# First block, layer entry: scratch for the normalised stream and the attention rotary moved from SBUF to PSUM banks 4 and 7

A Trainium2 kernel in raw Bass, reviewed for correctness before it was run.

## The reference

~~~python
import jax, jax.numpy as jnp
from jax import lax
import numpy as np
import math
D_MODEL = 1024
BATCH = 1
SEQ = 512
DEPTH = 2
HEAD_DIM = 64
N_Q_HEADS = 8
N_KV_HEADS = 2
GQA_GROUP = N_Q_HEADS // N_KV_HEADS
WINDOW = 128
ROPE_THETA = 10000.0
RET_HEADS = 4
RET_QK_DIM = 128
RET_V_DIM = 2 * RET_QK_DIM
RET_CHUNK = 128
RET_THETA = 10000.0
D_FF = 4 * D_MODEL
EPS = 1e-6
ATT_Q = N_Q_HEADS * HEAD_DIM
ATT_KV = N_KV_HEADS * HEAD_DIM
RET_QK = RET_HEADS * RET_QK_DIM
RET_V = RET_HEADS * RET_V_DIM
SPLIT_SIZES = (ATT_Q, ATT_KV, ATT_KV, RET_QK, RET_QK, RET_V, RET_V, D_MODEL, D_MODEL)
W_IN = sum(SPLIT_SIZES)
SPLIT_POINTS = tuple(int(v) for v in np.cumsum(SPLIT_SIZES)[:-1])
def rmsnorm(x, g):
    xf = x.astype(jnp.float32)
    y = xf * lax.rsqrt(jnp.mean(xf * xf, axis=-1, keepdims=True) + EPS)
    return (y * g.astype(jnp.float32)).astype(x.dtype)
def rope_half(x, pos):
    half = x.shape[-1] // 2
    inv = ROPE_THETA ** (-jnp.arange(half, dtype=jnp.float32) / half)
    ang = pos.astype(jnp.float32)[:, None] * inv[None, :]
    cos = jnp.cos(ang)[None, :, None, :]
    sin = jnp.sin(ang)[None, :, None, :]
    xf = x.astype(jnp.float32)
    x1, x2 = xf[..., :half], xf[..., half:]
    return jnp.concatenate([x1 * cos - x2 * sin, x2 * cos + x1 * sin], axis=-1).astype(x.dtype)
def rotate_every_two(x):
    x1, x2 = x[..., ::2], x[..., 1::2]
    return jnp.stack([-x2, x1], axis=-1).reshape(x.shape)
def retention_rotation(x, pos):
    dk = x.shape[-1]
    theta = 1.0 / (RET_THETA ** jnp.linspace(0.0, 1.0, dk // 2, dtype=jnp.float32))
    theta = jnp.repeat(theta, 2)
    ang = pos.astype(jnp.float32)[:, None] * theta[None, :]
    cos = jnp.cos(ang)[None, :, None, :]
    sin = jnp.sin(ang)[None, :, None, :]
    xf = x.astype(jnp.float32)
    return (xf * cos + rotate_every_two(xf) * sin).astype(x.dtype)
def sliding_window_sink_attention(q, k, v, sinks):
    B, S = q.shape[0], q.shape[1]
    C = WINDOW
    nb = S // C
    qb = q.reshape(B, nb, C, N_KV_HEADS, GQA_GROUP, HEAD_DIM)
    kb = k.reshape(B, nb, C, N_KV_HEADS, HEAD_DIM)
    vb = v.reshape(B, nb, C, N_KV_HEADS, HEAD_DIM)
    def band(t):
        prev = jnp.pad(t, ((0, 0), (1, 0), (0, 0), (0, 0), (0, 0)))[:, :-1]
        return jnp.concatenate([prev, t], axis=2)
    kk, vv = band(kb), band(vb)
    s = jnp.einsum('bnqhgd,bnkhd->bnhgqk', qb, kk).astype(jnp.float32) * (HEAD_DIM ** -0.5)
    qi = jnp.arange(C)[:, None] + C
    kj = jnp.arange(2 * C)[None, :]
    rel = qi - kj
    valid = (rel >= 0) & (rel < WINDOW)
    first = (jnp.arange(nb) > 0)[:, None, None] | (kj >= C)[None]
    mask = valid[None] & first
    s = jnp.where(mask[None, :, None, None], s, -jnp.inf)
    sink = jnp.broadcast_to(
        sinks.astype(jnp.float32).reshape(1, 1, N_KV_HEADS, GQA_GROUP, 1, 1),
        s.shape[:-1] + (1,))
    p = jax.nn.softmax(jnp.concatenate([s, sink], axis=-1), axis=-1)[..., :-1]
    o = jnp.einsum('bnhgqk,bnkhd->bnqhgd', p.astype(v.dtype), vv)
    return o.reshape(B, S, ATT_Q)
def chunkwise_retention(q, k, v):
    B, S = q.shape[0], q.shape[1]
    C = RET_CHUNK
    nc = S // C
    log_g = jnp.log(1.0 - 2.0 ** (-5.0 - jnp.arange(RET_HEADS, dtype=jnp.float32)))
    idx = jnp.arange(C, dtype=jnp.float32)
    rel = idx[:, None] - idx[None, :]
    dmask = jnp.where(rel[None] >= 0, jnp.exp(log_g[:, None, None] * jnp.maximum(rel, 0.0)[None]), 0.0)
    qc = q.astype(jnp.float32).reshape(B, nc, C, RET_HEADS, RET_QK_DIM)
    kc = k.astype(jnp.float32).reshape(B, nc, C, RET_HEADS, RET_QK_DIM)
    vc = v.astype(jnp.float32).reshape(B, nc, C, RET_HEADS, RET_V_DIM)
    s = jnp.einsum('bnihd,bnjhd->bnhij', qc, kc) * dmask[None, None]
    inner = jnp.einsum('bnhij,bnjhe->bnihe', s, vc)
    zeta = jnp.exp(log_g[None, :] * (C - 1.0 - idx)[:, None])
    kv = jnp.einsum('bnjhd,bnjhe->nbhde', kc, vc * zeta[None, None, :, :, None])
    g_chunk = jnp.exp(log_g * C)[None, :, None, None]
    def step(R, kv_n):
        return R * g_chunk + kv_n, R
    R0 = jnp.zeros((B, RET_HEADS, RET_QK_DIM, RET_V_DIM), jnp.float32)
    _, R_prev = lax.scan(step, R0, kv)
    xi = jnp.exp(log_g[None, :] * (idx + 1.0)[:, None])
    cross = jnp.einsum('bnihd,nbhde->bnihe', qc, R_prev) * xi[None, None, :, :, None]
    return (inner + cross).reshape(B, S, RET_HEADS, RET_V_DIM)
def hybrid_layer(x, g_mix, w_in, sinks, w_a, w_b, w_out, g_mlp, w_up, w_down):
    B, S, _ = x.shape
    pos = jnp.arange(S)
    h = rmsnorm(x, g_mix)
    z = h @ w_in
    aq, ak, av, rq, rk, rv, rg, ga, gb = jnp.split(z, SPLIT_POINTS, axis=-1)
    aq = rope_half(aq.reshape(B, S, N_Q_HEADS, HEAD_DIM), pos)
    ak = rope_half(ak.reshape(B, S, N_KV_HEADS, HEAD_DIM), pos)
    av = av.reshape(B, S, N_KV_HEADS, HEAD_DIM)
    ya = sliding_window_sink_attention(aq, ak, av, sinks) @ w_a
    rq = retention_rotation(rq.reshape(B, S, RET_HEADS, RET_QK_DIM), pos)
    rk = retention_rotation(rk.reshape(B, S, RET_HEADS, RET_QK_DIM), pos) * (RET_QK_DIM ** -0.5)
    rv = rv.reshape(B, S, RET_HEADS, RET_V_DIM)
    r = chunkwise_retention(rq, rk, rv)
    r = r * lax.rsqrt(jnp.mean(r * r, axis=-1, keepdims=True) + EPS)
    r = r.reshape(B, S, RET_V) * jax.nn.silu(rg.astype(jnp.float32))
    yb = r.astype(x.dtype) @ w_b
    mixed = jax.nn.sigmoid(ga) * ya + jax.nn.sigmoid(gb) * yb
    x = x + mixed @ w_out
    h2 = rmsnorm(x, g_mlp)
    x = x + jnp.square(jax.nn.relu(h2 @ w_up)) @ w_down
    return x
def first_inputs(seed: int = 0) -> dict:
    key = jax.random.key(seed)
    ks = jax.random.split(key, 12)
    f32 = jnp.float32
    def nrm(k, shape, fan_in):
        return jax.random.normal(k, shape, f32) * (fan_in ** -0.5)
    return {
        "x": jax.random.normal(ks[0], (BATCH, SEQ, D_MODEL), f32),
        "g_mix": 1.0 + 0.05 * jax.random.normal(ks[1], (DEPTH, D_MODEL), f32),
        "w_in": nrm(ks[2], (DEPTH, D_MODEL, W_IN), D_MODEL),
        "sinks": 0.5 * jax.random.normal(ks[3], (DEPTH, N_Q_HEADS), f32),
        "w_a": nrm(ks[4], (DEPTH, ATT_Q, D_MODEL), ATT_Q),
        "w_b": nrm(ks[5], (DEPTH, RET_V, D_MODEL), RET_V),
        "w_out": nrm(ks[6], (DEPTH, D_MODEL, D_MODEL), D_MODEL),
        "g_mlp": 1.0 + 0.05 * jax.random.normal(ks[7], (DEPTH, D_MODEL), f32),
        "w_up": nrm(ks[8], (DEPTH, D_MODEL, D_FF), D_MODEL),
        "w_down": nrm(ks[9], (DEPTH, D_FF, D_MODEL), D_FF),
        "g_final": 1.0 + 0.05 * jax.random.normal(ks[10], (D_MODEL,), f32),
    }
def first_block(x, g_mix, w_in, sinks, w_a, w_b, w_out, g_mlp, w_up, w_down, g_final):
    for l in range(DEPTH):
        x = hybrid_layer(x, g_mix[l], w_in[l], sinks[l], w_a[l], w_b[l], w_out[l],
                         g_mlp[l], w_up[l], w_down[l])
    return rmsnorm(x, g_final)
CHUNK = 64
Q_BLOCK = 128
ATT_HEADS = 8
ATT_HEAD_DIM = 64
IDX_HEADS = 8
IDX_DIM = 64
TOPK_MAX = 256
ROPE_THETA_2 = 500000.0
ROPE_FRACTION_DIV = 4
GLA_HEADS = 4
GLA_DK = 128
GLA_DV = 256
GLA_GATE_RANK = 16
GLA_TAU = 16.0
D_FF_2 = 2816
CONV_WIDTH = 3
LN_EPS = 1e-5
DN_ALPHA = (2.0 * DEPTH) ** 0.25
DN_BETA = (8.0 * DEPTH) ** -0.25
ATT_WIDTH = ATT_HEADS * ATT_HEAD_DIM
IDXQ_WIDTH = IDX_HEADS * IDX_DIM
GLA_K_WIDTH = GLA_HEADS * GLA_DK
GLA_V_WIDTH = GLA_HEADS * GLA_DV
IN_SPLITS = (ATT_WIDTH, ATT_WIDTH, ATT_WIDTH,
             IDXQ_WIDTH, IDX_DIM, IDX_HEADS,
             GLA_K_WIDTH, GLA_K_WIDTH, GLA_V_WIDTH, GLA_GATE_RANK, GLA_V_WIDTH,
             D_MODEL, D_MODEL)
IN_WIDTH = sum(IN_SPLITS)
F32 = jnp.float32
def layer_norm(x, g, b):
    xf = x.astype(F32)
    mu = jnp.mean(xf, axis=-1, keepdims=True)
    var = jnp.mean(jnp.square(xf - mu), axis=-1, keepdims=True)
    return ((xf - mu) * lax.rsqrt(var + LN_EPS) * g.astype(F32) + b.astype(F32)).astype(x.dtype)
def partial_rope(x, pos):
    dh = x.shape[-1]
    rd = dh // ROPE_FRACTION_DIV
    half = rd // 2
    inv = ROPE_THETA_2 ** (-jnp.arange(half, dtype=F32) * 2.0 / rd)
    ang = pos.astype(F32)[..., None] * inv
    cos = jnp.cos(ang)[:, :, None, :]
    sin = jnp.sin(ang)[:, :, None, :]
    xr = x[..., :rd].astype(F32)
    x1, x2 = xr[..., :half], xr[..., half:]
    rot = jnp.concatenate([x1 * cos - x2 * sin, x2 * cos + x1 * sin], axis=-1)
    return jnp.concatenate([rot.astype(x.dtype), x[..., rd:]], axis=-1)
def dsa_attention(q, k, v, q_idx, k_idx, w_idx):
    B, S, H, Dh = q.shape
    topk = min(TOPK_MAX, S // 4)
    nb = S // Q_BLOCK
    key_chunk = jnp.arange(S) // CHUNK
    k_idx32 = k_idx.astype(F32)
    def to_blocks(a):
        return jnp.moveaxis(a.reshape((B, nb, Q_BLOCK) + a.shape[2:]), 1, 0)
    def block(args):
        qb, qib, wb, start = args
        q_chunk = (start + jnp.arange(Q_BLOCK)) // CHUNK
        admissible = key_chunk[None, :] <= q_chunk[:, None]
        dots = jnp.einsum('bqhd,bsd->bqhs', qib.astype(F32), k_idx32) * (IDX_DIM ** -0.5)
        score = jnp.einsum('bqhs,bqh->bqs', jax.nn.relu(dots),
                           wb.astype(F32) * (IDX_HEADS ** -0.5))
        score = jnp.where(admissible[None], score, -jnp.inf)
        top_val, top_idx = lax.top_k(score, topk)
        valid = jnp.isfinite(top_val)
        k_sel = jax.vmap(lambda kk, ii: kk[ii])(k, top_idx)
        v_sel = jax.vmap(lambda vv, ii: vv[ii])(v, top_idx)
        logits = jnp.einsum('bqhd,bqkhd->bhqk', qb.astype(F32), k_sel.astype(F32)) * (Dh ** -0.5)
        logits = jnp.where(valid[:, None], logits, -jnp.inf)
        p = jax.nn.softmax(logits, axis=-1)
        return jnp.einsum('bhqk,bqkhd->bqhd', p, v_sel.astype(F32)).astype(q.dtype)
    starts = jnp.arange(nb) * Q_BLOCK
    out = lax.map(block, (to_blocks(q), to_blocks(q_idx), to_blocks(w_idx), starts))
    return jnp.moveaxis(out, 0, 1).reshape(B, S, H, Dh)
def gla_chunked(q, k, v, log_a):
    B, S, H, Dk = q.shape
    Dv = v.shape[-1]
    nc = S // CHUNK
    def chunks(a):
        return jnp.moveaxis(a.astype(F32).reshape((B, nc, CHUNK) + a.shape[2:]), 1, 0)
    def step(state, inp):
        qc, kc, vc, lac = inp
        cum = jnp.cumsum(lac, axis=1)
        total = cum[:, -1]
        k_dec = kc * jnp.exp(total[:, None] - cum)
        state = jnp.exp(total)[..., None] * state + jnp.einsum('bchk,bchv->bhkv', k_dec, vc)
        out = jnp.einsum('bchk,bhkv->bchv', qc, state)
        return state, out
    s0 = jnp.zeros((B, H, Dk, Dv), F32)
    _, o = lax.scan(step, s0, (chunks(q) * (Dk ** -0.5), chunks(k), chunks(v), chunks(log_a)))
    return jnp.moveaxis(o, 0, 1).reshape(B, S, H, Dv)
def hybrid_mixer(x, pos, w_in, gla_w_gate, gla_b_gate, gla_norm_g, p_attn, p_gla, w_out, b_out):
    B, S, _ = x.shape
    proj = x @ w_in
    offsets = np.cumsum(IN_SPLITS)[:-1].tolist()
    (aq, ak, av, iq, ik, iw, gq, gk, gv, g_lr, g_r, gate_a, gate_b) = jnp.split(proj, offsets, axis=-1)
    aq = partial_rope(aq.reshape(B, S, ATT_HEADS, ATT_HEAD_DIM), pos)
    ak = partial_rope(ak.reshape(B, S, ATT_HEADS, ATT_HEAD_DIM), pos)
    av = av.reshape(B, S, ATT_HEADS, ATT_HEAD_DIM)
    iq = partial_rope(iq.reshape(B, S, IDX_HEADS, IDX_DIM), pos)
    ik = partial_rope(ik[:, :, None, :], pos)[:, :, 0, :]
    ya = dsa_attention(aq, ak, av, iq, ik, iw).reshape(B, S, ATT_WIDTH) @ p_attn
    gate_logits = g_lr @ gla_w_gate + gla_b_gate
    log_a = jax.nn.log_sigmoid(gate_logits.astype(F32)) / GLA_TAU
    o = gla_chunked(gq.reshape(B, S, GLA_HEADS, GLA_DK),
                    gk.reshape(B, S, GLA_HEADS, GLA_DK),
                    gv.reshape(B, S, GLA_HEADS, GLA_DV),
                    log_a.reshape(B, S, GLA_HEADS, GLA_DK))
    mu = jnp.mean(o, axis=-1, keepdims=True)
    var = jnp.mean(jnp.square(o - mu), axis=-1, keepdims=True)
    o = (o - mu) * lax.rsqrt(var + LN_EPS) * gla_norm_g.astype(F32).reshape(GLA_HEADS, GLA_DV)
    o = o.reshape(B, S, GLA_V_WIDTH).astype(x.dtype) * jax.nn.silu(g_r)
    yb = o @ p_gla
    merged = jax.nn.sigmoid(gate_a) * ya + jax.nn.sigmoid(gate_b) * yb
    return merged @ w_out + b_out
def conv_ffn(x, w_up, conv_w, conv_b, w_down):
    u = x @ w_up
    c = u.shape[-1]
    u = lax.conv_general_dilated(u, conv_w[:, None, :], window_strides=(1,),
                                 padding=[(CONV_WIDTH - 1, 0)],
                                 dimension_numbers=('NWC', 'WIO', 'NWC'),
                                 feature_group_count=c) + conv_b
    a, b = jnp.split(u, 2, axis=-1)
    return (jax.nn.gelu(a) * b) @ w_down
def second_inputs(seed: int = 0) -> dict:
    key = jax.random.key(seed)
    ks = jax.random.split(key, 20)
    L, D = DEPTH, D_MODEL
    nrm = lambda k, shape, s: jax.random.normal(k, shape, F32) * s
    x = jax.random.normal(ks[0], (BATCH, SEQ, D), F32)
    offs = jax.random.randint(ks[1], (BATCH, 1), 0, 64) * CHUNK
    positions = (offs + jnp.arange(SEQ, dtype=jnp.int32)[None, :]).astype(jnp.int32)
    return {
        "x": x,
        "positions": positions,
        "w_in": nrm(ks[2], (L, D, IN_WIDTH), D ** -0.5),
        "gla_w_gate": nrm(ks[3], (L, GLA_GATE_RANK, GLA_K_WIDTH), GLA_GATE_RANK ** -0.5),
        "gla_b_gate": nrm(ks[4], (L, GLA_K_WIDTH), 0.1) + 1.0,
        "gla_norm_g": 1.0 + nrm(ks[5], (L, GLA_V_WIDTH), 0.02),
        "p_attn": nrm(ks[6], (L, ATT_WIDTH, D), ATT_WIDTH ** -0.5),
        "p_gla": nrm(ks[7], (L, GLA_V_WIDTH, D), GLA_V_WIDTH ** -0.5),
        "w_mix_out": nrm(ks[8], (L, D, D), DN_BETA * D ** -0.5),
        "b_mix_out": nrm(ks[9], (L, D), 0.02),
        "ln1_g": 1.0 + nrm(ks[10], (L, D), 0.02),
        "ln1_b": nrm(ks[11], (L, D), 0.02),
        "w_up": nrm(ks[12], (L, D, 2 * D_FF_2), D ** -0.5),
        "conv_w": nrm(ks[13], (L, CONV_WIDTH, 2 * D_FF_2), CONV_WIDTH ** -0.5),
        "conv_b": nrm(ks[14], (L, 2 * D_FF_2), 0.02),
        "w_down": nrm(ks[15], (L, D_FF_2, D), DN_BETA * D_FF_2 ** -0.5),
        "ln2_g": 1.0 + nrm(ks[16], (L, D), 0.02),
        "ln2_b": nrm(ks[17], (L, D), 0.02),
    }
def second_block(x, positions, w_in, gla_w_gate, gla_b_gate, gla_norm_g, p_attn, p_gla,
              w_mix_out, b_mix_out, ln1_g, ln1_b, w_up, conv_w, conv_b, w_down, ln2_g, ln2_b):
    for l in range(DEPTH):
        y = hybrid_mixer(x, positions, w_in[l], gla_w_gate[l], gla_b_gate[l], gla_norm_g[l],
                         p_attn[l], p_gla[l], w_mix_out[l], b_mix_out[l])
        x = layer_norm(DN_ALPHA * x + y, ln1_g[l], ln1_b[l])
        y = conv_ffn(x, w_up[l], conv_w[l], conv_b[l], w_down[l])
        x = layer_norm(DN_ALPHA * x + y, ln2_g[l], ln2_b[l])
    return x
def setup_inputs(seed=0):
    out = dict(first_inputs(seed))
    for name, value in second_inputs(seed + 1).items():
        if name != "x":
            out[name + "_2"] = value
    return out
def reference(
    x, g_mix, w_in, sinks, w_a, w_b, w_out, g_mlp, w_up, w_down, g_final, positions_2, w_in_2,
    gla_w_gate_2, gla_b_gate_2, gla_norm_g_2, p_attn_2, p_gla_2, w_mix_out_2, b_mix_out_2,
    ln1_g_2, ln1_b_2, w_up_2, conv_w_2, conv_b_2, w_down_2, ln2_g_2, ln2_b_2,
):
    x = first_block(
        x, g_mix, w_in, sinks, w_a, w_b, w_out, g_mlp, w_up, w_down, g_final,
    )
    return second_block(
        x, positions_2, w_in_2, gla_w_gate_2, gla_b_gate_2, gla_norm_g_2, p_attn_2, p_gla_2,
        w_mix_out_2, b_mix_out_2, ln1_g_2, ln1_b_2, w_up_2, conv_w_2, conv_b_2, w_down_2,
        ln2_g_2, ln2_b_2,
    )
_drawn_inputs = setup_inputs
def setup_inputs(seed=0):
    import zlib
    import numpy as np
    out = dict(_drawn_inputs(seed))
    spreads = {}
    factors = {'sinks': 6.766,
     'gla_b_gate_2': 4.4,
     'gla_norm_g_2': 8.0,
     'b_mix_out_2': 2.699,
     'conv_b_2': 6.002}
    for name, (base, spread) in spreads.items():
        noise = np.random.default_rng([zlib.crc32(name.encode()), seed]).standard_normal(out[name].shape)
        drawn = base * np.exp(spread * noise) if base else spread * noise
        out[name] = __import__('jax').numpy.asarray(drawn.astype(out[name].dtype))
    for name, factor in factors.items():
        out[name] = (out[name] * factor).astype(out[name].dtype)
    return out
~~~

## The kernel before

This version passed the check below.

Parts that the change does not touch are left out, as marked.

~~~python
from contextlib import ExitStack
import numpy as np
import concourse.bass as bass
from concourse import mybir
F32 = mybir.dt.float32
F32R = mybir.dt.float32r
I32 = mybir.dt.int32
ALU = mybir.AluOpType
ACT = mybir.ActivationFunctionType
AX = mybir.AxisListType.X
P = 128
D = 1024
S = 512
DEPTH = 2
KD = D // P
NB = S // P
EPS = 1e-6
LN_EPS = 1e-5
NEG = -1.0e30
TAKEN = -3.0e38
PANEL = 2048
HD = 64
WINDOW = 128
RET_HEADS, RET_QK, RET_V = 4, 128, 256
D_FF = 4 * D
FF1_GROUPS = 8
TOPK = min(256, S // 4)
GLA_HEADS, GLA_DK, GLA_DV, GLA_RANK, GLA_TAU = 4, 128, 256, 16, 16.0
D_FF2 = 2816
FF2_GROUPS = D_FF2 // (2 * P)
DN_ALPHA = (2.0 * DEPTH) ** 0.25
ROPE_ORDER = np.r_[0:16, 32:48, 16:32, 48:64]
NPA = 33 + 4 * FF1_GROUPS
NPB = 39 + 3 * FF2_GROUPS
NPANELS = DEPTH * (NPA + NPB)
CREDIT = 8
POOL_CENTRED = (4, 5, 6, 7)
# ... lines 38 to 89 left out
VA = dict(g_mix=0, g_mlp=8, sinks=16)
VB = dict(gla_g=0, b_mix=8, ln1_g=16, ln1_b=24, ln2_g=32, ln2_b=40, conv_b=48, conv_w=92, g_final=224)
VW = 232
# ... lines 93 to 107 left out
CA = dict(ident=0, ones=128, decay=512, xi=1024, zeta=1536, mask=1540)
CB = dict(ident=0, ones=128, later=384, total=512, inv=514)
CW = 1796
def _constants():
# ... lines 112 to 136 left out
    dim = np.tile(ROPE_ORDER, 2)
# ... lines 138 to 145 left out
SWAP_A = [r ^ 16 for r in range(32)]
SWAP_R = [r ^ 1 for r in range(32)]
SWAP_B = [(r + 8) % 16 if r < 16 else r for r in range(32)]
# ... lines 149 to 169 left out
def program(nc, stream, x_in, consts_in, rot_in, vec_in, wgate_in, pos_in, out, marks):
    ctx = ExitStack()
    with ctx:
        def sb(name, shape, dt=F32):
            return ctx.enter_context(nc.sbuf_tensor(name, shape, dt))
        def sem(name):
            return ctx.enter_context(nc.semaphore(name))
        X = sb("x", [P, KD, S])
        XH, XL = sb("x_hi", [P, KD, S], F32R), sb("x_lo", [P, KD, S], F32R)
        with nc.sbuf_tensor("scratch", [P, 2 * KD, S], F32) as scratch:
            YSCR = scratch
        YH, YL = sb("y_hi", [P, KD, S], F32R), sb("y_lo", [P, KD, S], F32R)
        WH, WL = sb("w_hi", [P, 2, PANEL], F32R), sb("w_lo", [P, 2, PANEL], F32R)
        RAW = sb("w_raw", [P, 2, PANEL])
        with nc.sbuf_tensor("arena", [P, 28, S], F32) as arena:
            AR = arena
        sb("arena_lower", [P, 12, S])
        OWN_H, OWN_L = {}, {}
        for p in range(2):
            OWN_H[p], OWN_L[p] = sb("own_hi%d" % p, [P, PANEL], F32R), sb("own_lo%d" % p, [P, PANEL], F32R)
        TMP = sb("tmp", [P, 4, S])
        CT = sb("ct", [P, CW])
        ROT = sb("rotary", [P, 2, S])
        VEC = sb("vec", [P, 2, VW])
        ST = sb("stats", [P, 108])
        WG = sb("w_gate", [P, S])
        PS = ctx.enter_context(nc.psum_tensor("ps", [P, 8, S], F32))
# ... lines 197 to 211 left out
        G = unit(20, 8)
        SB = unit(0, 8)
# ... lines 214 to 269 left out
                    ins = nc.gpsimd.tensor_tensor(low(c)[:, o:o + S], RAW[:, c, o:o + S], high(c)[:, o:o + S].bitcast(F32),
                                                  ALU.subtract)
                    ins.then_inc(first_low if q < 3 else lo_ready, 1)
            first = 2
            for end in sorted(c for c, p in own_place.items() if p == 0) + [NPANELS]:
                if end > first:
                    with pool.Fori(0, (end - first) // 2) as i:
                        low_half(first, i, 0)
                        low_half(first, i, 1)
                for c in range(end - (end - first) % 2, min(end + 2, NPANELS)):
                    low_half(c, 0, 0)
                first = end + 2
            t, l = "b", DEPTH - 1
            pool.wait_ge(sems["act"], marks.get((t, l, "mean_kept"), ("act", 1))[1])
            for n, k in enumerate(POOL_CENTRED):
                pool.tensor_tensor(X[:, k, :], X[:, k, :], TMP[:, 3, :], ALU.add).then_inc(sems["pool"], 1)
                marks[(t, l, "ln2_centered", k)] = ("pool", n + 1)
        def bases(t, l):
            if t == "a":
                return 4 * FF1_GROUPS * l, 8 * FF1_GROUPS * l, 4 * FF1_GROUPS * l
            g1, g2 = FF1_GROUPS * DEPTH, FF2_GROUPS * l
            return 4 * (g1 + g2), 8 * (g1 + g2), 4 * g1 + 2 * g2
        def tiles_b(i):
            return ((8, 9), (10, 11), (12,), (0, 1), (2, 3), (4, 5), (6, 7))[i]
        def columns_b(j):
            return slice(P, S) if 8 <= j < 12 else slice(0, S)
        def dots_behind(j):
            return ((), (), (0, 1), (2, 3), (4, 5), (6, 7), (8, 9), (10, 11))[j]
        def mask_b(b):
            if b == 3:
                return YSCR[:, KD, :]
            o = 18 * S + (0, 128, 384)[b]
            return AR[:, :, :].rearrange("p a s -> p (a s)")[:, o:o + (b + 1) * P]
        def pairs_a(l):
            out = []
            for i in range(16):
                n, j = i // 4, i % 4
                k0, nk = max(n - 1, 0), min(n + 1, 2)
                out.append(dict(nk=nk * P, part=n, q=AR[:, j, n * P:(n + 1) * P], k=AR[:, 4, k0 * P:(k0 + nk) * P],
                                v=lambda kb, k0=k0: AR[:, 5, (k0 + kb) * P:(k0 + kb + 1) * P],
                                mask=CT[:, 1796 - nk * P:1796], sink=2 * j,
                                ready=[("a", l, "v_read"), ("a", l, "roped", 4), ("a", l, "roped", j | 1)],
                                o=lambda m, n=n, j=j: AR[:, 14 + j:14 + j + m, n * P:(n + 1) * P]))
            return out
        def pairs_b(l):
            out = []
            for i in range(16):
                b, j = i // 4, i % 4
                out.append(dict(nk=(b + 1) * P, part=b, q=AR[:, j, b * P:(b + 1) * P], k=AR[:, 4 + j, 0:(b + 1) * P],
                                v=lambda kb, j=j: AR[:, 14 + kb, 2 * j * 64:(2 * j + 2) * 64],
                                mask=mask_b(b), sink=None,
                                ready=[("b", l, "roped", 7)] + [("read", "b", l, "av", p, m) for p in range(2) for m in range(2)],
                                o=lambda m, b=b, j=j: AR[:, 8 + j:8 + j + m, b * P:(b + 1) * P]))
            return out
# ... lines 324 to 364 left out
        OWN_COLUMNS = 96
# ... lines 366 to 376 left out
        def _(pe):
            T = Steps(pe, "pe", sems["pe"], marks, sems)
# ... lines 379 to 635 left out
            def ffn(l, t, ff, groups, kt, base_t, base_d, base_h, h_ready, behind_panel=None, behind_tile=None):
# ... lines 637 to 639 left out
                def first_up():
# ... lines 641 to 643 left out
                    for k in range(KD - 2):
# ... lines 645 to 649 left out
                        for j in range(4):
                            c = (k * 2 + j % 2) * P
                            pe.matmul(PS[:, j, :], high(ff + j // 2)[:, c:c + P], XL[:, k, :], start=False, stop=False)
                    offset_sum(t, l, "ln2", 4, (t, l, "x2_scaled", 0))
                    for j in range(4):
                        for k in (KD - 2, KD - 1):
# ... lines 656 to 658 left out
                            mm = split_products(PS[:, j, :], k, k == KD - 1, high(ff + j // 2)[:, c:c + P],
                                                low(ff + j // 2)[:, c:c + P], XH[:, k, :], XL[:, k, :])
                        mm.then_inc(up_full, 1)
                def up(g, s):
                    n = up_panel(ff, g, per)
                    slot = (up_panel(ff, s if isinstance(g, int) else s + 2, per)) % 2
                    for p in range(2):
                        pe.wait_ge(lo_ready, n + p + 3)
                        if isinstance(g, int) and g == 0 and p == 0:
                            if l or t == "b":
                                pe.wait_ge(up_read, base_t)
                            for k in range(KD):
                                T.after(h_ready(k), own=False)
                                for m in range(2):
                                    c = (k * 2 + m) * P
                                    mm = split_products(PS[:, m, :], k, k == KD - 1, high(ff)[:, c:c + P],
                                                        low(ff)[:, c:c + P], XH[:, k, :], XL[:, k, :])
                                    if k == KD - 1:
                                        mm.then_inc(up_full, 1)
# ... lines 678 to 680 left out
                        for m in range(2):
# ... lines 682 to 686 left out
                            for k in range(KD):
# ... lines 688 to 690 left out
                                mm = split_products(PS[:, j, :], k, k == KD - 1, wh[:, c:c + P], wl[:, c:c + P],
                                                    XH[:, k, :], XL[:, k, :])
                            mm.then_inc(up_full, 1)
                            if behind_tile and isinstance(g, int) and g == 0 and j == 2:
# ... lines 695 to 775 left out
            for l in range(DEPTH):
                w, t = at_a(l), "a"
                h_ready = lambda k: (t, l, "h_lo", k)
                u_ready = lambda k: (t, l, "u_lo", k)
                gemm_first(w["q"], KD, 2, XH, XL, u_ready, lambda m: (t, l, "q", m), high_ready=lambda k: (t, l, "u_hi", k))
                if l == 0:
                    T.after("ident_ones", own=False)
                keys = gemm_rows(w["kv"], KD, 2, XH, XL, u_ready, lambda m: (t, l, "q", 4 + m))
                if l == 0:
                    run(keys, 4)
                token_sums(TMP[:, 2, :], 4, (t, l, "n1_acc", KD - 1), (t, l, "n1_ms"))
                bank_reader[4] = (t, l, "n1_root")
                run(keys, 2)
                spread(5, (t, l, "n1_inverse"), (t, l, "n1_spread"))
                bank_reader[5] = (t, l, "n1_scaled", KD - 1)
                for _ in keys:
                    pass
                gemm_first(w["q"] + 2, KD, 2, XH, XL, u_ready, lambda m: (t, l, "q", 2 + m), lambda k: (t, l, "u_read", k))
                marks[(t, l, "u_read", KD - 1)] = marks[(t, l, "q", 3)]
                T.after(("read", t, l, "q", 5), bank_reader[6], own=False)
                for n in range(NB):
                    mm = pe.transpose(PS[:, 6, n * P:(n + 1) * P], AR[:, 18, n * P:(n + 1) * P], CT[:, 0:128])
                T.done(mm, t, l, "v_tok")
                def retention_tiles(p, halves=False):
                    return gemm_tiles(w["rq"] + p, KD, 2, XH, XL, h_ready, lambda m: (t, l, "rqk", 2 * p + m), halves)
                gemm_first(w["rq"], KD, 2, XH, XL, h_ready, lambda m: (t, l, "rqk", m), high_ready=lambda k: (t, l, "h_hi", k))
                bank_reader[6] = (t, l, "v_read")
                T.after("consts_a", own=False)
                def fillers():
                    for p in range(1, 4):
                        yield from retention_tiles(p, True)
                    for p in range(4):
                        yield from gemm_tiles(w["ga"] + p, KD, 2, XH, XL, h_ready, lambda m: (t, l, "ga", 2 * p + m), True)
                    yield from tok_tiles(w["rv0"], h_ready, lambda m: (t, l, "rv", 0, m), True)
                attention(pairs_a(l), l, t, fillers(), 2 if l == 0 else 0)
                for p in range(2):
                    if p:
                        gemm(w["wa"] + p, 4, 4, YH, YL, lambda k: (t, l, "ao_lo", k), lambda m: (t, l, "wa", 4 * p + m))
                    else:
                        gemm_first(w["wa"], 4, 4, YH, YL, lambda k: (t, l, "ao_lo", k), lambda m: (t, l, "wa", m),
                                   high_ready=lambda k: (t, l, "ao_hi", k))
                ring[0] = 2
                gates = gate_tiles(l, w, t)
                def fillers():
                    for h in range(RET_HEADS):
                        yield from gemm_tiles(w["rv"] + 2 * h + 1, KD, 2, XH, XL, h_ready, lambda m: (t, l, "rg", h, m))
                        if h + 1 < RET_HEADS:
                            yield from tok_tiles(w["rv"] + 2 * h + 2, h_ready, lambda m: (t, l, "rv", h + 1, m))
                    yield from gates
                def retention_squares(h):
                    column_sums(lambda e: AR[:, 2, :], 1, 3, lambda e: (t, l, "r_sq_sum", h),
# ... lines 827 to 873 left out
            for l in range(DEPTH):
# ... lines 875 to 880 left out
                else:
                    index = gemm_two_rows(w["iq"], banks, lambda k: ("f", 0, "u_lo", k), lambda k: ("f", 0, "u_hi", k),
                                          lambda m: (t, l, "q", 8 + m), columns_b(8), lambda k: ("f", 0, "u_read", k))
                    run(index, 2)
                    token_sums(TMP[:, 2, :], 4, ("f", 0, "n1_acc", KD - 1), ("f", 0, "n1_ms"))
                    bank_reader[4] = ("f", 0, "n1_root")
                    run(index)
                    spread(5, ("f", 0, "n1_inverse"), ("f", 0, "n1_spread"))
                    bank_reader[5] = ("f", 0, "n1_scaled", KD - 1)
                    for _ in index:
                        pass
                    marks[("f", 0, "u_read", KD - 1)] = marks[(t, l, "q", 11)]
                gemm(w["misc"], KD, 1, XH, XL, h_ready, lambda m: (t, l, "q", 12))
                def index_weights():
                    T.after((t, l, "small_copied"), bank_reader[6], own=False)
# ... lines 896 to 898 left out
                def dots(i):
                    b, j, bank = 1 + i // 4, i % 4, 4 + 2 * (i % 2)
                    T.after((t, l, "dots_read", i - 2) if i >= 2 else (t, l, "roped", 12), (t, l, "iw_read"),
                            bank_reader[7], own=False)
                    for v in range(2):
# ... lines 904 to 907 left out
                for i in range(3, 7):
                    work = gemm_tiles(w["iq"] + i, KD, 2, XH, XL, h_ready, lambda m: (t, l, "q", tiles_b(i)[m]))
                    for j in tiles_b(i):
                        run(work)
# ... lines 912 to 920 left out
                for p in range(3):
                    gemm(w["ga"] + p, KD, 2, XH, XL, h_ready, lambda m: (t, l, "ga", 2 * p + m))
                def fillers():
                    for p in range(3, 4):
                        yield from gemm_tiles(w["ga"] + p, KD, 2, XH, XL, h_ready, lambda m: (t, l, "ga", 2 * p + m), True)
                    for p in range(2):
                        yield from gemm_tiles(w["gq"] + p, KD, 2, XH, XL, h_ready, lambda m: (t, l, "gq", 2 * p + m), True)
                    for p in range(2):
                        yield from tok_tiles(w["gk"] + p, h_ready, lambda m: (t, l, "gk", p, m), True)
# ... lines 930 to 1021 left out
        def _(act):
            A = Steps(act, "act", sems["act"], marks, sems)
# ... lines 1024 to 1043 left out
            def read(name, dst, func=ACT.Copy, *after, **kw):
                A.after(name, *after)
                A.done(act.activation(dst, bank_of(*name), func, **kw), *(("read",) + name))
            def split_hi(dst, src, after, name, own=True):
                A.after(*after, own=own)
                A.done(act.activation(dst, src, ACT.Copy), *name)
# ... lines 1050 to 1158 left out
            def ffn(l, t, ff, groups, kt, base_t, base_d, base_h, beside=iter(())):
# ... lines 1160 to 1185 left out
                def up(gc, gi, i):
# ... lines 1187 to 1190 left out
                    for p in range(2):
# ... lines 1192 to 1204 left out
                        for m in range(2):
                            j = 2 * p + m
                            if kt == 2:
# ... lines 1208 to 1214 left out
                                tap, bias = VB["conv_w"] + 88 + ch, VB["conv_b"] + ch
                                act.activation(AR[:, j, :], PS[:, j, :], ACT.Identity, scale=VEC[:, l % 2, bass.ds(tap, 1)],
                                               bias=VEC[:, l % 2, bass.ds(bias, 1)]).then_inc(conv_begun, 1)
                                if final and j == 2:
                                    hi(down_panel(ff, gc, per, groups))
# ... lines 1220 to 1284 left out
            def last_entry():
                x_ready = lambda k: ("a", DEPTH - 1, "ffn_out", k)
                squared = norm_squares("f", 0, "n1", x_ready)
                for k in range(KD):
                    A.after(x_ready(k), "vec%d" % (DEPTH - 1))
                    g = VB["g_final"] + k
                    A.done(act.activation(XH[:, k, :], X[:, k, :], ACT.Copy, scale=VEC[:, 1, g:g + 1]), "f", 0, "u_hi", k)
                    yield
                    if k < 6:
# ... lines 1294 to 1299 left out
            def entry(l):
# ... lines 1301 to 1303 left out
                def stream_hi(k):
                    A.after(x_ready(k), "vec%d" % l)
                    g = VA["g_mix"] + k
                    A.done(act.activation(XH[:, k, :], X[:, k, :], ACT.Copy, scale=VEC[:, l % 2, g:g + 1]), t, l, "u_hi", k)
                for k in range(KD):
                    stream_hi(k)
# ... lines 1310 to 1321 left out
                read_first(l)
                if l == 0:
                    hi(at_a(l)["kv"] + 1)
                token_root(4, (t, l, "n1_ms"), (t, l, "n1_root"))
            act.dma_start(VEC[:, 0, :], vec_in[0]).then_inc(first_vec, 16)
            marks["vec0"] = ("first_vec", 16)
            const_dma(act, CT[:, 0:256], consts_in[0, :, 0:256], "ident_ones")
            warm_root()
            hi(0)
            entries = [entry(l) for l in range(DEPTH)] + [last_entry()]
            for l in range(DEPTH):
                w, t = at_a(l), "a"
                for _ in entries[l]:
                    pass
                if l:
                    hi(w["kv"] + 1)
                read((t, l, "q", 4), AR[:, 4, :])
                read((t, l, "q", 5), AR[:, 18, :])
                hi(w["q"] + 3)
                if l == 0:
                    const_dma(act, CT[:, 256:CW], consts_in[0, :, 256:CW], "consts_a")
                for k in range(KD):
                    if k == 6:
                        hi(w["rq"] + 1)
                    split_hi(XH[:, k, :], TMP[:, k % 2, :], [(t, l, "n1_scaled", k), (t, l, "u_read", k)], (t, l, "h_hi", k),
                             own=False)
                for m in range(2, 4):
                    read((t, l, "q", m), AR[:, m, :])
                for n in range(NB):
                    A.after((t, l, "v_tok"), (t, l, "n1_inverse"))
                    c = slice(n * P, (n + 1) * P)
                    A.done(act.activation(AR[:, 5, c], PS[:, 6, c], ACT.Copy, scale=ST[:, 104 + n:105 + n]), t, l, "v_read")
                def retention_reads(p):
                    if p > 1:
                        hi(w["rq"] + p + 1)
                    for m in range(2):
                        read((t, l, "rqk", 2 * p + m), AR[:, 6 + 2 * p + m, :])
                        yield
                def filler_reads():
                    for p in range(1, 4):
                        yield from retention_reads(p)
                    for p in range(4):
                        hi(w["ga"] + p + 1)
                        for m in range(2):
                            read((t, l, "ga", 2 * p + m), G[:, 2 * p + m, :], ACT.Sigmoid)
                            if (p, m) == (3, 1):
                                hi(w["wa"])
                            yield
                    for m in range(2):
# ... lines 1371 to 1376 left out
                if l == 0:
                    run(fill)
                    const_dma(act, VEC[:, 1, :], vec_in[1], "vec1")
                A.after((t, l, "roped", 3))
                const_dma(act, ROT[:, :, :], rot_in[1], ("rot", l, 1))
                attention(pairs_a(l), l, t, fill)
                hi(w["wa"] + 1)
                if l + 1 < DEPTH:
                    A.after((t, l, "roped", 12))
                    const_dma(act, ROT[:, :, :], rot_in[0], ("rot", l + 1, 0))
                def rv_reads(h):
# ... lines 1388 to 1405 left out
                for h in range(RET_HEADS + 1):
# ... lines 1407 to 1414 left out
                    if h:
                        for e in range(2):
                            i = 2 * (h - 1) + e
                            split_hi(YH[:, i, :], AR[:, 18 + e, :], [(t, l, "r_gated", h - 1, e), (t, l, "wa", 7)],
                                     (t, l, "r_hi", i))
                    if h < RET_HEADS:
# ... lines 1421 to 1430 left out
                def stream_hi(k):
                    A.after(("read", t, l, "wo", k), (t, l, "merged_read", k))
                    g = VA["g_mlp"] + k
                    A.done(act.activation(XH[:, k, :], X[:, k, :], ACT.Copy, scale=VEC[:, l % 2, g:g + 1]), t, l, "h2_hi", k)
                for k in range(6):
                    stream_hi(k)
# ... lines 1437 to 1445 left out
                if l == 0:
                    A.after((t, l, "h2_lo", KD - 1))
                    const_dma(act, VEC[:, 0, :], vec_in[2], "vec2")
                ffn(l, t, w["ff"], FF1_GROUPS, 4, *bases(t, l), entries[l + 1])
            for _ in entries[DEPTH]:
# ... lines 1451 to 1453 left out
            for k in range(KD):
                if k == 4:
                    hi(misc + 1, used=panel_used(misc - 3))
                split_hi(XH[:, k, :], X[:, k, :], [("f", 0, "n1_scaled", k), ("f", 0, "u_read", k)], ("b", 0, "x_hi", k), own=False)
            const_dma(act, VEC[:, 1, :], vec_in[3], "vec3")
            for l in range(DEPTH):
                w, t = at_b(l), "b"
# ... lines 1461 to 1599 left out
                mixer_gemms(l, w, t, gates, squaring)
                for which, gain in (("ln1", VB["ln1_g"]), ("ln2", VB["ln2_g"])):
                    if which == "ln2":
                        if l + 1 < DEPTH:
# ... lines 1604 to 1615 left out
                    for k in range(KD + 2):
                        if k < KD and split:
                            b = VEC[:, l % 2, gain + k + 8:gain + k + 9]
                            A.after((t, l, which + "_scaled", k), own=False)
                            A.done(act.activation(XH[:, k, :], X[:, k, :], ACT.Identity, bias=b), t, l, which + "_hi", k)
# ... lines 1621 to 1623 left out
                        if j >= 0:
                            b = VEC[:, l % 2, gain + j + 8:gain + j + 9]
                            A.after((t, l, which + "_scaled", j), (t, l, which + "_split", j) if split else None, own=False)
                            if which == "ln1":
# ... lines 1628 to 1641 left out
        def _(dve):
            V = Steps(dve, "dve", sems["dve"], marks, sems)
# ... lines 1644 to 1646 left out
            V.done(dve.memset(TMP[:, 3, 0:2 * P], 1.0), "warm_tile")
            def lo(dst, src, high, after, name, own=True):
                V.after(*after, own=own)
                V.done(dve.tensor_tensor(dst, src, high.bitcast(F32), ALU.subtract), *name)
            def rope(x, swap, name, after, part=TMP[:, 2, :], columns=slice(0, S)):
                V.after(*after)
                V.done(dve.stream_shuffle(part, x, swap))
# ... lines 1654 to 1687 left out
            def entry(l):
                t = "a"
                adding = square_sums(t, l, "n1")
                for k in range(KD):
                    g = VA["g_mix"] + k
                    V.after((t, l, "u_hi", k), "vec%d" % l, own=False)
                    V.done(dve.scalar_tensor_tensor(XL[:, k, :], X[:, k, :], VEC[:, l % 2, g:g + 1],
                                                    XH[:, k, :].bitcast(F32), ALU.mult, ALU.subtract), t, l, "u_lo", k)
                    if k and l:
# ... lines 1697 to 1700 left out
            def last_entry():
                adding = square_sums("f", 0, "n1")
                for k in range(KD):
                    g = VB["g_final"] + k
                    V.after(("f", 0, "u_hi", k), "vec%d" % (DEPTH - 1), own=False)
                    V.done(dve.scalar_tensor_tensor(XL[:, k, :], X[:, k, :], VEC[:, 1, g:g + 1],
                                                    XH[:, k, :].bitcast(F32), ALU.mult, ALU.subtract), "f", 0, "u_lo", k)
                    if k:
                        run(adding)
                    yield
                for _ in adding:
                    pass
            def scale_stream(gain):
                for k in range(KD + 1):
                    if k < KD:
                        V.after(("f", 0, "n1_spread"), own=False)
                        V.done(dve.scalar_tensor_tensor(X[:, k, :], X[:, k, :], VEC[:, 1, gain + k:gain + k + 1],
                                                        PS[:, 5, :], ALU.mult, ALU.mult), "f", 0, "n1_scaled", k)
                    if k:
                        j = k - 1
                        lo(XL[:, j, :], X[:, j, :], XH[:, j, :], [("b", 0, "x_hi", j)], ("b", 0, "x_lo", j), own=False)
            def scale_again(t, l, gain):
                for k in range(KD + 1):
                    if k < KD:
                        V.after(*[(t, l, "h_hi", k - 2), (t, l, "h_lo", k - 2)] if k >= 2 else [], own=False)
                        V.done(dve.scalar_tensor_tensor(TMP[:, k % 2, :], X[:, k, :], VEC[:, l % 2, gain + k:gain + k + 1],
                                                        PS[:, 5, :], ALU.mult, ALU.mult), t, l, "n1_scaled", k)
                    if k:
                        j = k - 1
                        lo(XL[:, j, :], TMP[:, j % 2, :], XH[:, j, :], [(t, l, "h_hi", j)], (t, l, "h_lo", j), own=False)
            def attention(pairs, l, t, beside):
                steps = steps_of(pairs, t)
                last = len(steps) - 1
                def maxima(i):
                    n, nk, c = len(steps[i]), steps[i][0]["nk"], 32 + 16 * (i % 2)
                    pr = probs(i, n * nk)
                    sink = steps[i][0]["sink"]
                    V.after((t, l, "s", i), (t, l, "pt", i - 3) if i >= 3 else None, (t, l, "mask", steps[i][0]["part"]))
                    for u, U in enumerate(steps[i]):
                        for v in range(2):
                            h = 2 * u + v
                            least = ST[:, 16 + sink + h:17 + sink + h] if sink is not None else -TAKEN
                            e = slice(u * nk, (u + 1) * nk)
                            V.done(dve.tensor_tensor_reduce(pr[:, v, e], U["mask"], PS[:, 4 + v, e], -(HD ** -0.5), least,
                                                            ALU.add, ALU.min, ST[:, c + 4 + h:c + 5 + h]), t, l, "s_read", i)
                    marks[(t, l, "negmax", i)] = ("dve", V.n)
                    if sink is not None:
                        V.after()
                        V.done(dve.tensor_tensor(ST[:, c + 12:c + 12 + 2 * n], ST[:, c + 4:c + 4 + 2 * n],
                                                 ST[:, 16 + sink:16 + sink + 2 * n], ALU.subtract), t, l, "negmax", i)
                def normalise(i):
                    n, nk, c = len(steps[i]), steps[i][0]["nk"], 32 + 16 * (i % 2)
                    pr = probs(i, n * nk)
                    V.after((t, l, "exp", i))
# ... lines 1755 to 1779 left out
                for j in range(4):
                    lo(YL[:, j, :], AR[:, 14 + j, :] if t == "a" else AR[:, 8 + j, :], YH[:, j, :],
                       [(t, l, "ao_hi", j)], (t, l, "ao_lo", j))
            def branch_gate(l, t):
# ... lines 1784 to 1809 left out
            def mixer_gemms(l, t):
# ... lines 1811 to 1813 left out
                for m in range(8):
# ... lines 1815 to 1818 left out
                    V.done(dve.tensor_tensor(G[:, m, :], G[:, m, :], SB[:, m, :], ALU.add), t, l, "merged", m)
                    lo(XL[:, m, :], G[:, m, :], XH[:, m, :], [(t, l, "merged_hi", m), (t, l, "gb", 7)],
                       (t, l, "merged_lo", m))
                if rot is not None:
                    rot_tables(rot)
                def stream_lo(k):
                    g = VA["g_mlp"] + k
                    V.after((t, l, "h2_hi", k), own=False)
                    V.done(dve.scalar_tensor_tensor(XL[:, k, :], X[:, k, :], VEC[:, l % 2, g:g + 1],
                                                    XH[:, k, :].bitcast(F32), ALU.mult, ALU.subtract), t, l, "h2_lo", k)
                adding = square_sums(t, l, "n2") if t == "a" else iter(())
# ... lines 1830 to 1847 left out
            def ffn(l, t, groups, kt, base_t, base_d, base_h, adding):
# ... lines 1849 to 1854 left out
                def up(gc, gi, i):
# ... lines 1856 to 1858 left out
                    for p in range(2):
                        if kt == 2:
                            for m in range(2):
                                j = 2 * p + m
                                ch = 2 * g + m + (2 * FF2_GROUPS if p else 0)
                                for tap in (1, 2):
                                    n = S - tap
                                    wv = VEC[:, l % 2, bass.ds(VB["conv_w"] + 88 - 44 * tap + ch, 1)]
                                    if tap == 1:
                                        dve.wait_ge(conv_begun, base_c + 4 * g + j + 1)
# ... lines 1869 to 1930 left out
                        up(g + 1, 0, 0)
                    if kt == 4 or g < groups - 2:
                        down(g, 0, 0)
                    elif g == groups - 2:
                        down_pair(g)
                dve.wait_ge(down_added, CREDIT + base_d + 8 * groups)
                for _ in adding:
                    pass
            entries = [entry(l) for l in range(DEPTH)] + [last_entry()]
            for l in range(DEPTH):
                t = "a"
                for b in range(4):
                    marks[(t, l, "mask", b)] = marks.get("consts_a", ("const", 16))
                for _ in entries[l]:
                    pass
                o = VA["sinks"]
                V.after((t, l - 1, "negmax") if l else None)
                V.done(dve.tensor_scalar(ST[:, 16:24], VEC[:, l % 2, o:o + 8], -1.0, None, ALU.mult))
                token_inverse(t, l, "n1")
                for e in range(2):
                    V.after((t, l, "n1_spread"), ("rot", l, 0))
                    V.done(dve.tensor_tensor(ROT[:, e, :], ROT[:, e, :], PS[:, 5, :], ALU.mult))
                early = (0,) if l == 0 else (0, 1, 4)
                for j in early:
                    rope(AR[:, j, :], SWAP_A, (t, l, "roped", j), [("read", t, l, "q", j)])
                scale_again(t, l, VA["g_mix"])
                for j in [j for j in (4, 1, 2, 3) if j not in early]:
                    rope(AR[:, j, :], SWAP_A, (t, l, "roped", j), [("read", t, l, "q", j)])
                def retention_ropes():
                    for j in range(8):
                        rope(AR[:, 6 + j, :], SWAP_R, (t, l, "roped", 5 + j), [("read", t, l, "rqk", j), ("rot", l, 1)],
                             YSCR[:, KD + 7, :])
                        yield
                attention(pairs_a(l), l, t, retention_ropes())
                branch_gate(l, t)
                def per_chunk(c0):
                    return CT[:, c0:c0 + P].unsqueeze(1).broadcast_to([P, NB, P])
                def chunks(ap):
                    return ap.rearrange("p (c i) -> p c i", c=NB)
                for h in range(RET_HEADS + 1):
                    if h:
                        V.after((t, l, "r_sq", h - 1, 0), (t, l, "r_sq", h - 1, 1))
                        V.done(dve.tensor_tensor(AR[:, 2, :], AR[:, 2, :], AR[:, 3, :], ALU.add), t, l, "r_sq_sum", h - 1)
                    if h < RET_HEADS:
                        dec, xi = CA["decay"] + h * P, CA["xi"] + h * P
                        V.after((t, l, "rs", h), (t, l, "r_out", h - 1, 1) if h else (t, l, "pt"))
                        V.done(dve.tensor_tensor(chunks(TMP[:, 0, :]), chunks(PS[:, 4, :]), per_chunk(dec), ALU.mult),
                               t, l, "rs_decayed", h)
                        V.after()
                        V.done(dve.tensor_tensor(chunks(TMP[:, 2, :]), chunks(AR[:, 6 + h, :]), per_chunk(xi), ALU.mult),
                               t, l, "qx", h)
                    if h:
# ... lines 1983 to 1999 left out
                    if h:
                        for e in range(2):
                            i = 2 * (h - 1) + e
                            lo(YL[:, i, :], AR[:, 18 + e, :], YH[:, i, :], [(t, l, "r_hi", i)], (t, l, "r_lo", i))
                mixer_gemms(l, t)
                token_inverse(t, l, "n2")
# ... lines 2006 to 2010 left out
            for l in range(DEPTH):
                t = "b"
                V.after("vec2" if l == 0 else "vec3")
                def rope_b(j):
                    c = columns_b(j)
                    rope(AR[:, j, c], SWAP_B, (t, l, "roped", j), [("read", t, l, "q", j), (t, l, "rot_tables")],
                         YSCR[:, KD + 1, c], c)
                for j in range(8, 13):
# ... lines 2019 to 2096 left out
                def gate(h):
                    for e in range(2):
                        g = VB["gla_g"] + 2 * h + e
                        V.after((t, l, "o_sq", h, e))
                        V.done(dve.scalar_tensor_tensor(AR[:, 18 + e, :], AR[:, 18 + e, :], VEC[:, l % 2, g:g + 1],
                                                        TMP[:, 3, :], ALU.mult, ALU.mult))
                        V.after(("read", t, l, "gr", h, e))
# ... lines 2104 to 2176 left out
def kernel(**inputs):
# ... lines 2178 to 2190 left out
    def build(marks):
        nc = bacc.Bacc("TRN2", target_bir_lowering=False, num_devices=1)
        args = [nc.dram_tensor(n, a.shape, mybir.dt.from_np(a.dtype), kind="ExternalInput").ap() for n, a in arrays.items()]
        args.append(nc.dram_tensor("y_t", (D, S), F32, kind="ExternalOutput").ap())
# ... lines 2195 to 2203 left out
~~~

## The change

While a layer of the first block rescales its stream by the RMS factor, the intermediate tile of each k now alternates between PSUM banks 4 and 7 instead of `TMP[:, 0, :]` and `TMP[:, 1, :]`. ScalarE then reads its split source from PSUM, the memory it is closer to. The attention rotary uses bank 7 for its shuffled half instead of `TMP[:, 2, :]`. TensorE's table of last bank readers gets entries for banks 4 and 7, so that attention takes the banks over only once the new users are finished.

~~~diff
--- before.py
+++ after.py
@@ -290,8 +290,10 @@
             g1, g2 = FF1_GROUPS * DEPTH, FF2_GROUPS * l
             return 4 * (g1 + g2), 8 * (g1 + g2), 4 * g1 + 2 * g2
         def tiles_b(i):
             return ((8, 9), (10, 11), (12,), (0, 1), (2, 3), (4, 5), (6, 7))[i]
+        def scaled_bank(k):
+            return (4, 7)[k % 2]
         def columns_b(j):
             return slice(P, S) if 8 <= j < 12 else slice(0, S)
         def dots_behind(j):
             return ((), (), (0, 1), (2, 3), (4, 5), (6, 7), (8, 9), (10, 11))[j]
@@ -798,8 +800,10 @@
                 T.done(mm, t, l, "v_tok")
                 def retention_tiles(p, halves=False):
                     return gemm_tiles(w["rq"] + p, KD, 2, XH, XL, h_ready, lambda m: (t, l, "rqk", 2 * p + m), halves)
                 gemm_first(w["rq"], KD, 2, XH, XL, h_ready, lambda m: (t, l, "rqk", m), high_ready=lambda k: (t, l, "h_hi", k))
+                bank_reader[4] = (t, l, "h_lo", KD - 2)
+                bank_reader[7] = (t, l, "roped", 3)
                 bank_reader[6] = (t, l, "v_read")
                 T.after("consts_a", own=False)
                 def fillers():
                     for p in range(1, 4):
@@ -1342,9 +1346,9 @@
                     const_dma(act, CT[:, 256:CW], consts_in[0, :, 256:CW], "consts_a")
                 for k in range(KD):
                     if k == 6:
                         hi(w["rq"] + 1)
-                    split_hi(XH[:, k, :], TMP[:, k % 2, :], [(t, l, "n1_scaled", k), (t, l, "u_read", k)], (t, l, "h_hi", k),
+                    split_hi(XH[:, k, :], PS[:, scaled_bank(k), :], [(t, l, "n1_scaled", k), (t, l, "u_read", k)], (t, l, "h_hi", k),
                              own=False)
                 for m in range(2, 4):
                     read((t, l, "q", m), AR[:, m, :])
                 for n in range(NB):
@@ -1722,13 +1726,13 @@
             def scale_again(t, l, gain):
                 for k in range(KD + 1):
                     if k < KD:
                         V.after(*[(t, l, "h_hi", k - 2), (t, l, "h_lo", k - 2)] if k >= 2 else [], own=False)
-                        V.done(dve.scalar_tensor_tensor(TMP[:, k % 2, :], X[:, k, :], VEC[:, l % 2, gain + k:gain + k + 1],
+                        V.done(dve.scalar_tensor_tensor(PS[:, scaled_bank(k), :], X[:, k, :], VEC[:, l % 2, gain + k:gain + k + 1],
                                                         PS[:, 5, :], ALU.mult, ALU.mult), t, l, "n1_scaled", k)
                     if k:
                         j = k - 1
-                        lo(XL[:, j, :], TMP[:, j % 2, :], XH[:, j, :], [(t, l, "h_hi", j)], (t, l, "h_lo", j), own=False)
+                        lo(XL[:, j, :], PS[:, scaled_bank(j), :], XH[:, j, :], [(t, l, "h_hi", j)], (t, l, "h_lo", j), own=False)
             def attention(pairs, l, t, beside):
                 steps = steps_of(pairs, t)
                 last = len(steps) - 1
                 def maxima(i):
@@ -1951,12 +1955,12 @@
                     V.after((t, l, "n1_spread"), ("rot", l, 0))
                     V.done(dve.tensor_tensor(ROT[:, e, :], ROT[:, e, :], PS[:, 5, :], ALU.mult))
                 early = (0,) if l == 0 else (0, 1, 4)
                 for j in early:
-                    rope(AR[:, j, :], SWAP_A, (t, l, "roped", j), [("read", t, l, "q", j)])
+                    rope(AR[:, j, :], SWAP_A, (t, l, "roped", j), [("read", t, l, "q", j)], PS[:, 7, :])
                 scale_again(t, l, VA["g_mix"])
                 for j in [j for j in (4, 1, 2, 3) if j not in early]:
-                    rope(AR[:, j, :], SWAP_A, (t, l, "roped", j), [("read", t, l, "q", j)])
+                    rope(AR[:, j, :], SWAP_A, (t, l, "roped", j), [("read", t, l, "q", j)], PS[:, 7, :])
                 def retention_ropes():
                     for j in range(8):
                         rope(AR[:, 6 + j, :], SWAP_R, (t, l, "roped", 5 + j), [("read", t, l, "rqk", j), ("rot", l, 1)],
                              YSCR[:, KD + 7, :])
~~~

## The check

The check is the build for the chip, then a run in the instruction-level simulator with its race detector on. The run must end, and the outputs must be finite and agree with the reference within bounds. The ways it can end:

A. it passes
B. a data race: two accesses to the same memory (SBUF, PSUM or DRAM) that nothing orders, a PSUM bank conflict among them
C. a semaphore race: a wait that different increments can meet, or an increment or clear that is not ordered with a wait and can change what the wait sees
D. deadlock or hang: instructions wait on each other for ever, whether the build finds the cycle, the simulator stops, or the run times out
E. NaN or inf turns up in an output or on the way
F. wrong values: finite, but they differ from the reference by more than the check allows
G. a read of memory that was never written or still holds another tile's data, or an access out of bounds
H. the build refuses the kernel: no space, an operand or instruction that the hardware rules do not allow, or a check of the builder such as low-precision accumulation
I. the chip stops the program with an error

## The review, before the run

**Bank 4, takeover by VectorE.** `token_sums(TMP[:, 2, :], 4, ...)` writes it and ScalarE's `token_root(4, ...)` reads it. VectorE's first write is `n1_scaled` 0. Before that, VectorE waited for `n1_spread` in the ROT loop. That mark follows `n1_inverse`, which needs the root. Ordered.

**Banks 4 and 7 inside `scale_again`, k ≥ 2.**
- `n1_scaled` k waits for `h_hi` k-2 and `h_lo` k-2, the two readers of the same bank.
- `h_hi` k waits for `n1_scaled` k, and `lo` j waits for `h_hi` j, so VectorE's own read after write is covered through ScalarE.
- ScalarE reads one bank while VectorE works in the other. With k = 1, 2: `h_hi` 1 in bank 7, `lo` 0 and `n1_scaled` 2 in bank 4. No collision.

**Bank 7 at k = 1.** This place deserves the least trust. The early ropes now use `PS[:, 7, :]` as `part`: j = 0 in layer 0, and j = 0, 1, 4 in layer 1. A rope must end by combining `part` into `x`, so its last instruction reads bank 7. `scale_again` follows directly:
- k = 0: the list is empty because of `if k >= 2 else []`, and `own=False`. No wait. Writes bank 4.
- k = 1: again no wait. Writes `PS[:, scaled_bank(1), :]`, which is bank 7.
- The first wait, for `h_hi` 0, comes only with `lo` 0, after that write.

The last rope's read of bank 7 and the write by `n1_scaled` 1 are thus two VectorE instructions with no semaphore between them. Before the change the pair did not exist: the rope used TMP slot 2 and k = 1 wrote slot 1.

The kernel treats such same-engine reuse as needing a wait. The `h_lo` k-2 entry is a wait by VectorE on its own previous instruction, purely for a write after a read, and `V.after()` defaults to `own=True`. In the Trainium skill, "VectorE: DVE Perf Modes" says that the drain between Vector instructions is no data fence. Its measurement is of read after write, so it does not settle this case on silicon. A detector that orders accesses only through semaphores would report it in layer 0.

**Ropes after `scale_again`.** They call `V.after` with own waits, so `h_lo` 7, and through it `h_hi` 7, is finished before bank 7 is shuffled into. Safe.

**Handover to TensorE.** The last use of bank 4 is `h_lo` 6, and of bank 7 `roped` 3 in both orders, (4, 1, 2, 3) and (2, 3). The `bank_reader` entries name exactly these. For bank 4, the rq product has already waited on every `h_lo`. Bank 7's entry relies on attention consulting `bank_reader[7]`, in lines not shown. The q, kv and rq products must also stay off bank 7; the visible use of banks 4, 5 and 6 for other work suggests a ring over 0 to 3.

**Layer 1 entry.** VectorE's `ffn` ends with `dve.wait_ge(down_added, CREDIT + base_d + 8 * groups)`, so the down-projection reads are over before a rope touches bank 7.

**Deadlock and counts.** No increments were added. `roped` 3 depends on q 3 and `h_hi`, both ahead of attention in program order. No cycle found.

**Operands.** Each visible changed VectorE instruction has at most one PSUM tensor input (bank 5 for the scaling, bank 4 or 7 for `lo`), and the scaling's PSUM output is fp32. This meets the limits in the Trainium skill's "PSUM — Partial Sum Buffer". The shuffle into PSUM is new, but the VectorE page lists a PSUM rate for it.

**Numerics and initialisation.** The same fp32 values pass through; every bank is written before it is read.

Chances: A 31%, B 58%, C 1%, D 2%, E 1%, F 2%, G 1%, H 3%, I 1%.

Forecast: B

## The result

The version failed with a data race.

~~~text
RaceCondition: Single-core race (core 0)
WRITE(ps) without proper synchronization with prior op READ(ps) which is DVE instruction #26, but this WRITE is only synchronized with DVE instructions through #25.
Prior Instruction I-20555 : DVE TensorTensor wait:S[dve_done]>=25 out=[dt.float32@arena_set:[[14336, 128], [1, 512]]] in=[dt.float32@arena_set:[[14336, 128], [1, 512]], dt.float32@ps_set+3584:[[4096, 128], [1, 512]]] op=AluOpType.add  update:S[dve_done]++1
Current Instruction I-20557 : DVE TensorScalarPtr out=[dt.float32@ps_set+3584:[[4096, 128], [1, 512]]] in=[dt.float32@x_set+512:[[4096, 128], [1, 512]], dt.float32@vec_set+1:[[464, 128], [1, 1]], dt.float32@ps_set+2560:[[4096, 128], [1, 512]]] op0=AluOpType.mult reverse0=False op1=AluOpType.mult reverse1=False apply_transpose=False is_tensor_scalar_addr=False is_scalar_tensor_tensor=True is_tensor_tensor_scan=False negate_second_output=False  update:S[dve_done]++1
~~~

## The repair

A later version passed the same check. Against the failing version:

~~~diff
--- before.py
+++ after.py
@@ -1720,19 +1720,19 @@
                         V.after(("f", 0, "n1_spread"), own=False)
                         V.done(dve.scalar_tensor_tensor(X[:, k, :], X[:, k, :], VEC[:, 1, gain + k:gain + k + 1],
                                                         PS[:, 5, :], ALU.mult, ALU.mult), "f", 0, "n1_scaled", k)
                     if k:
                         j = k - 1
                         lo(XL[:, j, :], X[:, j, :], XH[:, j, :], [("b", 0, "x_hi", j)], ("b", 0, "x_lo", j), own=False)
             def scale_again(t, l, gain):
                 for k in range(KD + 1):
                     if k < KD:
-                        V.after(*[(t, l, "h_hi", k - 2), (t, l, "h_lo", k - 2)] if k >= 2 else [], own=False)
+                        V.after(*[(t, l, "h_hi", k - 2), (t, l, "h_lo", k - 2)] if k >= 2 else [], own=(k < 2))
                         V.done(dve.scalar_tensor_tensor(PS[:, scaled_bank(k), :], X[:, k, :], VEC[:, l % 2, gain + k:gain + k + 1],
                                                         PS[:, 5, :], ALU.mult, ALU.mult), t, l, "n1_scaled", k)
                     if k:
                         j = k - 1
                         lo(XL[:, j, :], PS[:, scaled_bank(j), :], XH[:, j, :], [(t, l, "h_hi", j)], (t, l, "h_lo", j), own=False)
             def attention(pairs, l, t, beside):
                 steps = steps_of(pairs, t)
                 last = len(steps) - 1
                 def maxima(i):
~~~

## Why

**Which pair raced.** The offsets in the message identify both instructions.
- A PSUM bank holds 512 fp32 values here, so `ps_set+3584` is 7 × 512, which is bank 7. `ps_set+2560` is bank 5.
- The prior instruction is an add whose output and first input are `arena_set` at offset 0, with bank 7 as its second input. That is the closing add of the early rope on `AR[:, 0, :]`, which the change gave `PS[:, 7, :]` as `part`.
- The current instruction reads `x_set+512`, which is `X[:, 1, :]`, and `vec_set+1`, which is `VEC[:, 0, 1]` because `g_mix=0`. It writes bank 7. That is `n1_scaled` at k = 1 in layer 0, since `scaled_bank(1)` is 7.

**Why nothing ordered them.** In layer 0, `early = (0,)`, so that rope is the last VectorE work before `scale_again`. Its add is VectorE instruction #26, and it waited for `dve_done` to reach 25.

At k = 0 and k = 1 the argument list is empty (`if k >= 2 else []`) and `own=False`, so neither trip waits for anything before its `n1_scaled` write. `n1_scaled` 0 is therefore #27 and `n1_scaled` 1 is #28, counting in code order. When #28 writes bank 7, the last VectorE count its engine has waited for is still the 25 that #26 waited for. This is the tool's "only synchronized with DVE instructions through #25". The read of bank 7 by #26 lies one past that, so it is a write after a read with no wait between.

Before the change this pair did not exist. The rope's default `part` was `TMP[:, 2, :]`, while trips 0 and 1 wrote `TMP[:, 0, :]` and `TMP[:, 1, :]`. The absence of a wait at k < 2 was correct then. It became wrong when two separate scratch tiles were mapped to one bank.

**Layer 1.** There `early` is `(0, 1, 4)`, so the rope for j = 4 reads bank 7 last and the same two trips follow. The same race is expected from the code. The run reported only the layer 0 pair.

**The repair.** One expression changes: `own=False` becomes `own=(k < 2)`. At k = 0 the call now waits for VectorE's own earlier instructions, including the rope's add. VectorE's queue is in order, so the write at k = 1 comes after that wait too. The wait at k = 1 additionally covers `n1_scaled` 0.

From k = 2 on nothing changes. Those trips are already ordered by `h_hi` k-2 and `h_lo` k-2, the two readers of the bank being reused.

This supplies the missing order itself, because a real semaphore wait now stands between the read and the write. It covers layer 1 by the same line. Either of the two new waits alone should be enough for the reported pair (not run).

**What has nothing to do with it.** The new `bank_reader[4]` and `bank_reader[7]` entries, ScalarE's `split_hi` from PSUM, the `lo` source and the ropes after `scale_again` are identical in the failing and passing versions.

**What is not settled.** No run shows whether any output value was wrong in the failing version, because the race stopped it. The body of `rope` is largely left out. Its final read of bank 7 is known from the message.

## On a chip

Harm on a chip is not settled. The Trainium skill's VectorE page says the drain between Vector instructions is no data fence and reports stale reads for an unsynchronised read after write. It gives no measurement for this write after read, and it lists one intervening Vector instruction as enough to remove the staleness it did measure; here `n1_scaled` 0 stands between the two.

## The review in hindsight

The forecast and the named place were both right. The deciding step was to walk the first trips of `scale_again` separately from the steady state: "k = 1: again no wait. Writes `PS[:, scaled_bank(1), :]`, which is bank 7", and then to ask what VectorE had last done with bank 7. The review also compared with the old code, where the rope used TMP slot 2 and trip 1 used slot 1, which shows why the missing wait used to be harmless.

One link was inferred: "A rope must end by combining `part` into `x`". Those lines are left out, and the tool's prior instruction confirms it.

The review kept 31% for a pass and left open whether the detector orders same-engine accesses by program order. The kernel's own habit, which the review cited (`own=True` by default and a wait on `h_lo` k-2 for VectorE's own read), pointed to the answer.

## What to carry to other kernels

When scratch tiles are moved into fewer buffers, list the last reader and the last writer of each new buffer before a loop and compare them with the first trips that write it. A rotating loop often skips its waits for the first trips, so check that every earlier use of those slots is ordered before the first trips by some other wait, as bank 4's was here through `n1_spread` and bank 7's was not. In this run the race detector did not accept VectorE's program order as ordering for a write after a read: it looked for a wait between the two.
